# A change to a kernel

A Trainium2 kernel in raw Bass. Each change is traced through the code before it is run; then its result is given, and at the end why.

## The inputs

From the reference program:

~~~python
D_MODEL = 1024
BATCH = 1
SEQ = 512
DEPTH = 1
GRID_W = 64
D_CONV = 512
CONV_K = 31
NA_HEADS = 8
NA_HEAD_DIM = 64
D_NA = NA_HEADS * NA_HEAD_DIM
D_IN = 2 * D_CONV + 3 * D_NA
D_MIX = D_CONV + D_NA
WIN_H = 8
WIN_W = 16
QB = WIN_W
KBW = 2 * WIN_W
N_COL_BLOCKS = GRID_W // QB
N_EXPERTS = 32
TOP_K = 4
D_FF = D_MODEL
SWIGLU_LIMIT = 7.0
SWIGLU_ALPHA = 1.702
MOE_BLOCK = 128
EPS = 1e-5
kernel_name = "hybrid_conformer_conv_natten2d_moe_encoder"
_drawn_inputs = setup_inputs
def setup_inputs(seed: int = 0) -> dict:
    key = jax.random.key(seed)
    ks = jax.random.split(key, 22)
    def nrm(k, shape, scale):
        return jax.random.normal(k, shape, jnp.float32) * scale
    return {
        "x": nrm(ks[0], (BATCH, SEQ, D_MODEL), 1.0),
        "g_mix": 1.0 + nrm(ks[1], (DEPTH, D_MODEL), 0.02),
        "w_in": nrm(ks[2], (DEPTH, D_MODEL, D_IN), D_MODEL ** -0.5),
        "b_in": nrm(ks[3], (DEPTH, D_IN), 0.01),
        "conv_w": nrm(ks[4], (DEPTH, CONV_K, D_CONV), CONV_K ** -0.5),
        "conv_b": nrm(ks[5], (DEPTH, D_CONV), 0.01),
        "ln_g": 1.0 + nrm(ks[6], (DEPTH, D_CONV), 0.02),
        "ln_b": nrm(ks[7], (DEPTH, D_CONV), 0.01),
        "rpb": nrm(ks[8], (DEPTH, NA_HEADS, 2 * WIN_H - 1, 2 * WIN_W - 1), 0.02),
        "w_out": nrm(ks[9], (DEPTH, D_MIX, D_MODEL), D_MIX ** -0.5),
        "b_out": nrm(ks[10], (DEPTH, D_MODEL), 0.01),
        "g_ffn": 1.0 + nrm(ks[11], (DEPTH, D_MODEL), 0.02),
        "w_router": nrm(ks[12], (DEPTH, D_MODEL, N_EXPERTS), D_MODEL ** -0.5),
        "b_router": nrm(ks[13], (DEPTH, N_EXPERTS), 0.01),
        "w_gate": nrm(ks[14], (DEPTH, N_EXPERTS, D_MODEL, D_FF), D_MODEL ** -0.5),
        "b_gate": nrm(ks[15], (DEPTH, N_EXPERTS, D_FF), 0.01),
        "w_up": nrm(ks[16], (DEPTH, N_EXPERTS, D_MODEL, D_FF), D_MODEL ** -0.5),
        "b_up": nrm(ks[17], (DEPTH, N_EXPERTS, D_FF), 0.01),
        "w_down": nrm(ks[18], (DEPTH, N_EXPERTS, D_FF, D_MODEL), D_FF ** -0.5),
        "b_down": nrm(ks[19], (DEPTH, N_EXPERTS, D_MODEL), 0.01),
        "g_final": 1.0 + nrm(ks[20], (D_MODEL,), 0.02),
    }
def setup_inputs(seed=0):
    import zlib
    import numpy as np
    out = dict(_drawn_inputs(seed))
    spreads = {}
    factors = {'ln_b': 4.794,
     'rpb': 4.608,
     'b_gate': 8.0,
     'b_up': 8.0,
     'b_down': 8.0,
     'g_final': 8.702,
     'b_in': 2.667}
    for name, (base, spread) in spreads.items():
        noise = np.random.default_rng([zlib.crc32(name.encode()), seed]).standard_normal(out[name].shape)
        drawn = base * np.exp(spread * noise) if base else spread * noise
        out[name] = __import__('jax').numpy.asarray(drawn.astype(out[name].dtype))
    for name, factor in factors.items():
        out[name] = (out[name] * factor).astype(out[name].dtype)
    return out
~~~

## The kernel

This version passes the check below. Parts that the changes do not touch are left out, as marked.

~~~python
import numpy as np
import concourse.bass as bass
from concourse import mybir
from contextlib import ExitStack
F32 = mybir.dt.float32
F32R = mybir.dt.float32r
BF16 = mybir.dt.bfloat16
I32 = mybir.dt.int32
U32 = mybir.dt.uint32
ALU = mybir.AluOpType
ACT = mybir.ActivationFunctionType
AX = mybir.AxisListType
P = 128
SEQ, D_MODEL = 512, 1024
GRID_W, N_ROWS = 64, 8
QB = 16
NQ = GRID_W // QB
D_CONV, CONV_K = 512, 31
PAD = CONV_K // 2
HEADS, HEAD_DIM = 8, 64
WIN_H, WIN_W = 8, 16
N_EXPERTS, TOP_K, D_FF = 32, 4, 1024
EPS = 1e-5
SWIGLU_LIMIT, SWIGLU_ALPHA = 7.0, 1.702
NEG = 1e30
KD = D_MODEL // P
CC = D_CONV // P
HALF = D_MODEL // 2
RPB_H, RPB_W = 2 * WIN_H - 1, 2 * WIN_W - 1
RPB_PITCH = 64
RUN = WIN_H * RPB_PITCH
CAP = 112
EXTRA = (SEQ - 1) // CAP
MAX_OVERFLOW = (SEQ * TOP_K - 1) // CAP
N_BLOCKS = N_EXPERTS + MAX_OVERFLOW
COLS = N_BLOCKS + 2 - N_BLOCKS % 2
NJ = NQ * TOP_K
UNITS = 7
PIECES, PIECE = 12, 2048
HIGH_RING = 4
AHEAD = HIGH_RING - 1
POOL_PIECES = (11,)
DVE_PIECES = [i for i in range(PIECES) if i not in POOL_PIECES]
def encoder_kernel(nc, x, g_mix, w_in, b_in, conv_w, conv_b, ln_g, ln_b, rpb, w_out, b_out,
                   g_ffn, w_router, b_router, w_gate, b_gate, w_up, b_up, w_down, b_down,
                   g_final, out):
    ctx = ExitStack()
    with ctx:
        def sb(name, shape, dt=F32):
            return ctx.enter_context(nc.sbuf_tensor(name, shape, dt))
        def sem(name):
            return ctx.enter_context(nc.semaphore(name))
        rpb_pad = nc.dram_tensor("rpb_pad", [QB, HEADS * RPB_H + 1, RPB_PITCH], F32, kind="Internal").ap()
        xn2_rows = nc.dram_tensor("xn2_rows", [SEQ, D_MODEL], F32, kind="Internal").ap()
        y_rows = nc.dram_tensor("y_rows", [N_BLOCKS * CAP, D_MODEL], F32, kind="Internal").ap()
        free = [-(-nc.sbuf_base // 64) * 64]
        def area(name, shape, dt=F32):
            at = free[0]
            align = 32
            size = int(np.prod(shape[1:])) * (2 if dt == BF16 else 4)
            free[0] = at + -(-size // align) * align
            return nc.alloc_sbuf_tensor_at(name, shape, dt, offset=at), at
        def sb(name, shape, dt=F32):
            return area(name, shape, dt)[0]
        def over(name, at, word, shape, dt=F32R):
            return nc.alloc_sbuf_tensor_at(name, shape, dt, offset=at + 4 * word)
        h = sb("h", [P, NQ, D_MODEL])
        ring, ring_at = area("ring", [P, UNITS, KD * HALF])
        area_a, a_at = area("area_a", [P, 4096])
        area_q, q_at = area("area_q", [P, 2048])
        area_k, k_at = area("area_k", [P, 2048])
        area_v, v_at = area("area_v", [P, 2048])
        area_u, u_at = area("area_u", [P, CC * (SEQ + 2 * PAD)])
        area_m, m_at = area("area_m", [P, 4096])
        area_t, t_at = area("area_t", [P, HEADS * 384])
        w_high = over("w_high", ring_at, 0, [P, HIGH_RING, PIECE])
        piece_at = [(ring_at, 2 * 4096 + i * PIECE) for i in range(10)] + [(u_at, 0), (a_at, 2048)]
        w_raw = [over(f"w_raw{i}", *piece_at[i], [P, PIECE], F32) for i in range(PIECES)]
        w_low = [over(f"w_low{i}", *piece_at[i], [P, PIECE]) for i in range(PIECES)]
        bias_gu = over("bias_gu", a_at, 0, [P, D_MODEL])
        bias_d = over("bias_d", a_at, 1024, [P, D_MODEL])
        xT_high = over("xT_high", k_at, 0, [P, KD, CAP])
        xT_low = over("xT_low", k_at, 1024, [P, KD, CAP])
# ... lines 84 to 89 left out
        before = area_m[:, 1792:1920]
        def unit(s):
            return ring[:, s, :].rearrange("p (k f) -> p k f", k=KD)
        xnT = area_a[:, :].rearrange("p (k t) -> p k t", k=KD)
        qT = area_q[:, :].rearrange("p (k t) -> p k t", k=4)
        kT = area_k[:, :].rearrange("p (k t) -> p k t", k=4)
        v_sb = area_v[:, :].rearrange("p (n f) -> p n f", n=NQ)
        u_pad = area_u[:, :].rearrange("p (c t) -> p c t", c=CC)
        mixedT = area_m[:, :].rearrange("p (k t) -> p k t", k=KD)
        xn_tile = area_q[:, :].rearrange("p (b d) -> p b d", b=2)
        gmix_row = area_k[:, 0:1024]
        bout_row = area_k[:, 1024:2048]
# ... lines 102 to 104 left out
        raw_bias = area_m[:, 2048:3072].rearrange("p (b t) -> p b t", b=2)
        mask = area_m[:, 3072:3072 + 896]
        sq = area_u[:, 0:1024].rearrange("p (b t) -> p b t", b=2)
        ln_rs = area_u[:, 1024:1536]
        convT_out = [area_u[:, 0:512], area_u[:, 512:1024], area_u[:, 1536:2048], area_a[:, 3584:4096]]
        T_mid = area_t[:, :].rearrange("p (h t) -> p h t", h=HEADS)
        T_edge = ring[:, 0, :].rearrange("p (h e t) -> p h e t", h=HEADS, e=2)
        S_sb = area_a[:, 0:1152].rearrange("p (b t) -> p b t", b=3)
        P_sb = area_a[:, 1152:2304].rearrange("p (b t) -> p b t", b=3)
        PT_sb = area_a[:, 2304:3072].rearrange("p (b t) -> p b t", b=2)
        O_sb = area_a[:, 3072:3584]
        wr = area_t[:, 2048:2304].rearrange("p (k e) -> p k e", k=KD)
        br_row = area_t[:, 2304:2336]
        xn2 = area_a[:, :].rearrange("p (n d) -> p n d", n=NQ)
        xn2T = [a[:, :].rearrange("p (b k t) -> p b k t", b=2, k=KD) for a in (area_q, area_k)]
        gffn_row = area_v[:, 0:1024]
        gfin_row = area_v[:, 1024:2048]
        xg = area_m[:, 0:1024]
        y_sb = area_m[:, 1024:2048]
        bias_stage = area_v[:, 0:1024]
        g_lim = area_t[0:CAP, 0:1024].rearrange("p (b f) -> p b f", b=2)
        g_silu = area_t[0:CAP, 1024:2048].rearrange("p (b f) -> p b f", b=2)
        u_lim = area_q[0:CAP, 0:1024].rearrange("p (b f) -> p b f", b=2)
        h_tok = area_q[0:CAP, 1024:2048].rearrange("p (b f) -> p b f", b=2)
        exp_1h = area_u[:, 0:512].rearrange("p (i e) -> p i e", i=NJ)
        picked = area_u[:, 512:1024].rearrange("p (i e) -> p i e", i=NJ)
        cmp = area_u[:, 1024:1024 + MAX_OVERFLOW * N_EXPERTS]
        junk_norm = [area_t[:, 0:1024], area_t[:, 1024:2048]]
        junk = area_t[:, 0:1024]
        y_tok = ring[:, :, :].rearrange("p s f -> p (s f)").rearrange("p (i d) -> p i d", d=D_MODEL)
        rpb_tile = area_t[0:HEADS * RPB_H + 1, 2048:2048 + RPB_PITCH]
        neg_max, row_max, row_sum = (area_u[:, 2048 + 32 * i:2080 + 32 * i] for i in range(3))
        late_at = NJ * (CAP + COLS)
        top_val = area_t[:, late_at:late_at + 32].rearrange("p (n j) -> p n j", n=NQ)
        top_idx = over("top_idx", t_at, late_at + 32, [P, NQ, 8], U32)
        chosen = over("chosen", t_at, late_at + 64, [P, NQ, N_EXPERTS], BF16)
        tok_tab = over("tok_tab", t_at, late_at + 128, [CAP, COLS], I32)
        gates = area_t[:, late_at + 128 + COLS:late_at + 144 + COLS].rearrange("p (n j) -> p n j", n=NQ)
        gate_neg, gate_sum = (area_t[:, late_at + 144 + COLS + NQ * i:late_at + 148 + COLS + NQ * i] for i in range(2))
        first_slot, pos_i, slot = (over(name, t_at, 2048 + NJ * i, [P, NJ], I32)
                                   for i, name in enumerate(("first_slot", "pos_i", "slot")))
        ovf_exp = over("ovf_exp", t_at, 2048 + 3 * NJ, [1, MAX_OVERFLOW], I32)
        e_idx, rank, first_j, extra_j, is_extra, blk, pos, tmp_j = (area_q[:, NJ * i:NJ * (i + 1)] for i in range(8))
        counts, n_extra, first_extra, ovf_exp_f = (area_q[:, 128 + 32 * i:160 + 32 * i] for i in range(4))
        ovf_exp_f = ovf_exp_f[0:1, 0:MAX_OVERFLOW]
        cum = area_q[:, 256:256 + 4 * N_EXPERTS].rearrange("p (b e) -> p b e", b=2)
        ident = sb("ident", [P, P])
        mean_w, mean_at = area("mean_w", [P, P])
# ... lines 153 to 175 left out
        bank = [ctx.enter_context(nc.psum_tensor(f"bank{i}", [P, 512], F32)) for i in range(8)]
# ... lines 177 to 234 left out
        xn2_ready = sem("xn2_ready")
        xn2_stored = sem("xn2_stored")
        xn2_transposed = sem("xn2_transposed")
        xn2T_act = sem("xn2T_act")
        xn2T_dve = sem("xn2T_dve")
        logits_done = sem("logits_done")
        logits_ready = sem("logits_ready")
        top_ready = sem("top_ready")
        gate_exp = sem("gate_exp")
        gates_ready = sem("gates_ready")
        route_step = sem("route_step")
        chosen_ready = sem("chosen_ready")
        rank_done = sem("rank_done")
        onehots_ready = sem("onehots_ready")
        table_done = sem("table_done")
        table_ready = sem("table_ready")
        slot_ready = sem("slot_ready")
        zeros_ready = sem("zeros_ready")
        overflow_ready = sem("overflow_ready")
        xg_loaded = sem("xg_loaded")
        xg_transposed = sem("xg_transposed")
        high_ready = sem("high_ready")
        low_dve = sem("low_dve")
        low_pool = sem("low_pool")
        piece_used = sem("piece_used")
        selector_ready = sem("selector_ready")
        bias_rows_loaded = sem("bias_rows_loaded")
        bias_high = sem("bias_high")
        bias_split = sem("bias_split")
        xT_high_ready = sem("xT_high_ready")
        xT_low_ready = sem("xT_low_ready")
        g_limited = sem("g_limited")
        g_sig_ready = sem("g_sig_ready")
        g_silu_ready = sem("g_silu_ready")
        u_limited = sem("u_limited")
        h_tok_ready = sem("h_tok_ready")
        h_transposed = sem("h_transposed")
        hT_high_ready = sem("hT_high_ready")
        hT_low_ready = sem("hT_low_ready")
        y_ready = sem("y_ready")
        y_stored = sem("y_stored")
        y_back = [sem(f"y_back{n}") for n in range(NQ)]
        combined = sem("combined")
        ss3_ready = sem("ss3_ready")
        final_ready = sem("final_ready")
        out_stored = sem("out_stored")
        def row_bcast(ap, n, offset=0):
            return bass.AP(ap.tensor, ap.offset + offset, [[0, P], [1, n]])
        def by_block(ap):
            return ap[0].rearrange("(r n c) d -> n r c d", r=N_ROWS, c=QB)
        x_blocks, out_blocks = by_block(x), by_block(out)
        win_v = w_in[0].rearrange("(k p) f -> p k f", p=P)
        wout_v = w_out[0].rearrange("(k p) f -> p k f", p=P)
        wg_v, wu_v, wd_v = (w[0].rearrange("e (k p) f -> e p k f", p=P) for w in (w_gate, w_up, w_down))
        def piece_src(i, e):
            if i < 8:
                mat, half, ks = (wg_v, wu_v)[i // 2 % 2], i // 4, i % 2
                return mat[e, :, 4 * ks:4 * ks + 4, half * HALF:(half + 1) * HALF]
            return wd_v[e, :, 2 * (i - 8):2 * (i - 8) + 2, :]
        def wait_low(eng, b, i):
            if i in POOL_PIECES:
                eng.wait_ge(low_pool, len(POOL_PIECES) * b + POOL_PIECES.index(i) + 1)
            else:
                eng.wait_ge(low_dve, len(DVE_PIECES) * b + DVE_PIECES.index(i) + 1)
        def keys_of(n):
            return max(n - 1, 0), min(n + 2, NQ)
        def table_of(n, hd):
            if n == 0:
                return T_edge[:, hd, 0, :]
            if n == NQ - 1:
                return T_edge[:, hd, 1, :]
            return T_mid[:, hd, :]
        OUT_BANKS, T_BANKS = (2, 4), (0, 1, 3)
        PROJECT_AT = {10: (0, 0), 11: (1, 0), 13: (0, 1), 15: (1, 1)}
        RESIDUAL_AT = (14, 16)
        steps = [(n, hd) for n in range(NQ) for hd in range(HEADS)]
        NS = len(steps)
        block = ctx.enter_context(nc.Block())
        @block.sync
        def _(sp):
            for n in range(NQ):
                sp.dma_start(h[:, n, :], x_blocks[n]).then_inc(x_loaded[n], 16)
            sp.dma_start(stage[0:20, 0, :], b_in[0].rearrange("(c p) -> c p", p=P)).then_inc(stage_loaded, 16)
            sp.dma_start(stage[0:CONV_K * CC, 1, :],
                         conv_w[0].rearrange("k (c p) -> (k c) p", p=P)).then_inc(stage_loaded, 16)
            for i, col in enumerate((1, 0, 2, 3, 4)):
                sp.dma_start(unit(1 + i), win_v[:, :, col * HALF:(col + 1) * HALF]).then_inc(win_loaded[i], 16)
            sp.wait_ge(rpb_tile_loaded, 16)
# ... lines 323 to 341 left out
            def load(i, e):
                src = piece_src(i, e)
                sp.dma_start(w_raw[i][:, :].rearrange("p (k f) -> p k f", f=src.shape[2]), src).then_inc(raw_piece[i], 16)
            load(0, 0)
            load(1, 0)
# ... lines 347 to 354 left out
            load(10, 0)
            sp.wait_ge(xn2_stored, 16 * NQ)
            sp.wait_ge(xn2_transposed, 2 * NQ)
            load(11, 0)
            def weights(b, e):
                for i in range(PIECES):
                    sp.wait_ge(piece_used, PIECES * (b - 1) + i + 1)
                    load(i, e)
# ... lines 363 to 374 left out
        def _(pool):
# ... lines 376 to 403 left out
            def rstd_of(i, ready):
                g.tensor_scalar(ms[:, i:i + 1], ss[:, i:i + 1], 1.0 / D_MODEL, EPS, ALU.mult, ALU.add).then_inc(ms_ready, 1)
                pool.wait_ge(ms_ready, i + 1)
                g.tensor_tensor(rstd[:, i:i + 1], ms[:, i:i + 1], minus_half[:, :], ALU.pow).then_inc(rstd_ready, 1)
# ... lines 408 to 415 left out
            for hd in range(HEADS):
                pool.wait_ge(raw_loaded, 16 * N_ROWS * (hd // 2 + 1))
                raw = raw_bias[:, hd % 2, :].rearrange("p (r w) -> p r w", r=N_ROWS)
                for kind, (dst, m0, m1, o) in enumerate(((T_mid[:, hd, :], 0, 3, 0), (T_edge[:, hd, 0, :], 1, 3, 384),
                                                         (T_edge[:, hd, 1, :], 0, 2, 640))):
                    w = (m1 - m0) * P
# ... lines 422 to 424 left out
                                    ALU.add).then_inc(tables_ready, 1)
            for c in range(CC):
                pool.wait_ge(ln_rs_ready, 1)
                g.tensor_tensor(mixedT[:, c, :], mixedT[:, c, :], ln_rs, ALU.mult).then_inc(ln_scaled, 1)
            for c in range(CC):
                pool.wait_ge(silu_sig_ready, c + 1)
                g.tensor_scalar(mixedT[:, c, :], mixedT[:, c, :], colT[:, 24 + c:25 + c], colT[:, 28 + c:29 + c],
                                ALU.mult, ALU.add).then_inc(ln_affine, 1)
                pool.wait_ge(ln_affine, c + 1)
                by_blocks = convT_out[c].rearrange("p (n r q) -> p n r q", n=NQ, q=QB)
                g.tensor_tensor(by_blocks, mixedT[:, c, :].rearrange("p (r n q) -> p n r q", n=NQ, q=QB),
                                by_blocks, ALU.mult).then_inc(silu_ready, 1)
            for n in range(NQ):
                pool.wait_ge(ss2_ready, n + 1)
                rstd_of(NQ + n, ss2_ready)
            def gather(b):
                g.tensor_copy(tok_now[:, :], tok_tab[:, bass.ds(b, 1)])
                pool.drain()
                g.indirect_dma_start(out=xg[0:CAP, :], out_offset=None, in_=xn2_rows,
                                     in_offset=bass.IndirectOffsetOnAxis(ap=tok_now[:, 0:1], axis=0)).then_inc(xg_loaded, 16)
            pool.wait_ge(table_ready, 1)
            pool.wait_ge(xn2_stored, 16 * NQ)
            pool.wait_ge(wout_done, 2 * NQ)
            gather(0)
            def select(e):
                g.tensor_copy(selector[:, :], is_expert[:, bass.ds(e, 1)].to_broadcast([P, CAP])).then_inc(selector_ready, 1)
            def low_part(b, i):
                pool.wait_ge(high_ready, PIECES * b + i + 1)
                g.tensor_tensor(w_low[i][:, :], w_raw[i][:, :],
                                w_high[:, i % HIGH_RING, :].bitcast(F32), ALU.subtract).then_inc(low_pool, 1)
            def silu(b, half):
                pool.wait_ge(g_sig_ready, 2 * b + half + 1)
                g.tensor_tensor(g_silu[:, half], g_lim[:, half], g_silu[:, half], ALU.mult).then_inc(g_silu_ready, 1)
            def pool_block(b, next_e=None):
                pool.wait_ge(xg_loaded, 16 * (b + 1))
                pool.wait_ge(xg_transposed, b + 1)
                gather(b + 1)
                silu(b, 0)
                for i in POOL_PIECES:
                    if i < 7:
                        low_part(b, i)
                silu(b, 1)
                for i in POOL_PIECES:
                    if i >= 7:
                        low_part(b, i)
                if next_e is not None:
                    pool.wait_ge(piece_used, PIECES * b + 9)
                    select(next_e)
            select(0)
            pool_block(0, 1)
# ... lines 475 to 496 left out
        def _(act):
            s = nc.scalar
            act.dma_start(gmix_row, row_bcast(g_mix, D_MODEL)).then_inc(rows_loaded, 16)
            for i, vec in enumerate((conv_b, ln_g, ln_b)):
                act.dma_start(stage[20 + CC * i:20 + CC * (i + 1), 0, :],
                              vec[0].rearrange("(c p) -> c p", p=P)).then_inc(stage_loaded, 16)
            act.dma_start(bout_row, row_bcast(b_out, D_MODEL)).then_inc(bout_loaded, 16)
            def xnT_half(n):
                act.wait_ge(xn_transposed, 2 * n + 2)
                s.copy(xnT[:, 4:8, n * P:(n + 1) * P],
                       bank[4 + (2 * n + 1) % 4][:, :].rearrange("p (k t) -> p k t", k=4)).then_inc(xnT_act, 1)
            def pT_out(j):
                m0, m1 = keys_of(steps[j][0])
                w = (m1 - m0) * P
                act.wait_ge(p_transposed, j + 1)
                s.copy(PT_sb[:, 1, 0:w], bank[6][:, 0:w]).then_inc(pT_act, 1)
            for n in range(NQ):
                act.wait_ge(x_loaded[n], 16)
# ... lines 515 to 534 left out
            for n in range(NQ):
                act.wait_ge(proj_done, 16 + n + 1)
                s.copy(v_sb[:, n, :], bank[n][:, :]).then_inc(act_evac, 1)
            for c in range(CC):
                act.wait_ge(centred, c + 1)
# ... lines 540 to 568 left out
            def square2(n):
                act.wait_ge(h_ready, 2 * n + 2)
                if n:
                    act.wait_ge(ss2_ready, n)
                s.activation(junk, h[:, n, :], ACT.Square, accum_out=ss[:, NQ + n:NQ + n + 1]).then_inc(ss2_ready, 1)
            def xn2T_half(n):
                act.wait_ge(xn2_ready, n + 1)
                act.dma_start(xn2_rows[n * P:(n + 1) * P, :], xn2[:, n, :]).then_inc(xn2_stored, 16)
                act.wait_ge(xn2_transposed, 2 * n + 2)
                s.copy(xn2T[n // 2][:, n % 2, 4:8, :],
                       bank[T_BANKS[(2 * n + 1) % 3]][:, :].rearrange("p (k t) -> p k t", k=4)).then_inc(xn2T_act, 1)
            square2(0)
            square2(1)
            xn2T_half(0)
            square2(2)
            xn2T_half(1)
            square2(3)
            xn2T_half(2)
            xn2T_half(3)
            def high_part(b, i, first=False):
                act.wait_ge(raw_piece[i], 16 * (b + 1))
                if not (first and i <= AHEAD):
                    act.wait_ge(piece_used, PIECES * b + i - AHEAD)
                s.copy(w_high[:, i % HIGH_RING, :], w_raw[i][:, :]).then_inc(high_ready, 1)
            act.wait_ge(wout_done, 2 * NQ)
            for i in range(AHEAD):
                high_part(0, i, first=True)
            for n in range(NQ):
                act.wait_ge(top_ready, n + 1)
                s.mul(gate_neg[:, n:n + 1], top_val[:, n, 0:1], -1.0).then_inc(gate_exp, 1)
                act.wait_ge(gate_exp, 2 * n + 1)
                s.activation(gates[:, n, :], top_val[:, n, 0:TOP_K], ACT.Exp, bias=gate_neg[:, n:n + 1],
                             accum_out=gate_sum[:, n:n + 1]).then_inc(gate_exp, 1)
            act.wait_ge(xn2_transposed, 2 * NQ)
            act.wait_ge(xn2_stored, 16 * NQ)
            for i, mat in enumerate((b_gate, b_gate, b_up, b_up)):
                act.dma_start(bias_stage[32 * i:32 * i + 32, :], mat[0]).then_inc(bias_rows_loaded, 16)
            act.wait_ge(bias_rows_loaded, 64)
            s.copy(bias_gu[:, :], bias_stage).then_inc(bias_high, 1)
            act.wait_ge(bias_split, 2)
            for i in range(2):
                act.dma_start(bias_stage[32 * i:32 * i + 32, :], b_down[0]).then_inc(bias_rows_loaded, 16)
            act.wait_ge(bias_rows_loaded, 96)
            s.copy(bias_d[0:64, :], bias_stage[0:64, :]).then_inc(bias_high, 1)
            def rows_out(b):
                act.wait_ge(y_stored, 16 * (b + 1))
                act.wait_ge(piece_used, PIECES * (b + 1))
                for half in range(2):
                    s.copy(y_sb[0:CAP, half * HALF:(half + 1) * HALF], bank[4 + half][0:CAP, :]).then_inc(y_ready, 1)
                act.wait_ge(y_ready, 2 * b + 2)
                act.dma_start(y_rows[bass.ds(b * CAP, CAP), :], y_sb[0:CAP, :]).then_inc(y_stored, 16)
            def sigmoid(b, half):
                act.wait_ge(g_limited, 2 * b + half + 1)
                s.activation(g_silu[:, half], g_lim[:, half], ACT.Sigmoid, scale=SWIGLU_ALPHA).then_inc(g_sig_ready, 1)
            def four(ap, half):
                return ap[:, 4 * half:4 * half + 4, :]
            def out_of(i):
                return bank[i][:, 0:4 * CAP].rearrange("p (k t) -> p k t", k=4)
            def hT_high_part(b, half):
                act.wait_ge(h_transposed, 2 * b + half + 1)
                s.copy(four(hT_high, half), out_of(6 + half)).then_inc(hT_high_ready, 1)
            def xT_high_part(b, half):
                act.wait_ge(xg_transposed, b + 1)
                s.copy(four(xT_high, half), out_of(6 + half)).then_inc(xT_high_ready, 1)
            def act_block(b, first=False, has_next=True):
                for i in range(PIECES):
# ... lines 635 to 638 left out
                    if i == 9:
                        hT_high_part(b, 1)
                    if i + AHEAD < PIECES:
                        high_part(b, i + AHEAD, first)
                    elif has_next:
                        high_part(b + 1, i + AHEAD - PIECES)
                    if i in (2, 6):
                        sigmoid(b, i // 4)
# ... lines 647 to 656 left out
            with act.If(trips > 0):
                with act.Fori(N_EXPERTS, trips + N_EXPERTS) as b:
                    for i in range(AHEAD):
                        high_part(b, i)
                    act_block(b, has_next=False)
# ... lines 662 to 668 left out
        def _(dve):
# ... lines 670 to 682 left out
            v.tensor_scalar(win_hi[:, :], win_lo[:, :], WIN_W - 1.0, None, ALU.add)
            for kind, (o, a, w) in enumerate(((0, 0, 384), (384, 128, 256), (640, 0, 256))):
                v.tensor_scalar(mask[:, o:o + w], iota_u[:, a:a + w], win_lo[:, kind:kind + 1], None, ALU.is_ge).then_inc(mask_step, 1)
            dve.wait_ge(mask_step, 9)
            for kind, (o, a, w) in enumerate(((0, 0, 384), (384, 128, 256), (640, 0, 256))):
                v.scalar_tensor_tensor(mask[:, o:o + w], iota_u[:, a:a + w], win_hi[:, kind:kind + 1],
                                       mask[:, o:o + w], ALU.is_le, ALU.mult).then_inc(mask_step, 1)
# ... lines 690 to 729 left out
            for c in range(CC):
                v.tensor_tensor(mixedT[:, c, :], mixedT[:, c, :], bank[4][:, :], ALU.subtract).then_inc(centred, 1)
            def scores(i):
                n, hd = steps[i]
                m0, m1 = keys_of(n)
                w = (m1 - m0) * P
                dve.wait_ge(qk_done, i + 1)
                if i >= 3:
                    dve.wait_ge(exp_ready, i - 2)
                v.tensor_tensor_reduce(out=S_sb[:, i % 3, 0:w], in0=bank[i % 2][:, 0:w], in1=table_of(n, hd),
                                       scale=1.0, scalar=-3.0e38, op0=ALU.add, op1=ALU.max,
                                       accum_out=row_max[:, i:i + 1]).then_inc(s_ready, 1)
                dve.wait_ge(s_ready, i + 1)
                v.tensor_scalar(neg_max[:, i:i + 1], row_max[:, i:i + 1], -1.0, None, ALU.mult).then_inc(neg_max_ready, 1)
            def residual(n, half):
                dve.wait_ge(wout_done, 2 * n + half + 1)
                v.tensor_tensor(h[:, n, half * HALF:(half + 1) * HALF], h[:, n, half * HALF:(half + 1) * HALF],
                                bank[OUT_BANKS[half]][:, :], ALU.add).then_inc(h_ready, 1)
            dve.wait_ge(tables_ready, 3 * HEADS)
            dve.wait_ge(xb_ready, NQ)
            for i in range(NS + 4):
                if i < NS:
                    scores(i)
                for half, at in enumerate(RESIDUAL_AT):
                    n = (i - at) // HEADS
                    if i >= at and (i - at) % HEADS == 0 and n < NQ - 1:
# ... lines 756 to 780 left out
            def norm2(n):
                dve.wait_ge(rstd_ready, NQ + n + 1)
                v.scalar_tensor_tensor(xn2[:, n, :], h[:, n, :], rstd[:, NQ + n:NQ + n + 1], gffn_row,
                                       ALU.mult, ALU.mult).then_inc(xn2_ready, 1)
                dve.wait_ge(xn2_transposed, 2 * n + 1)
                v.tensor_copy(xn2T[n // 2][:, n % 2, 0:4, :],
                              bank[T_BANKS[2 * n % 3]][:, :].rearrange("p (k t) -> p k t", k=4)).then_inc(xn2T_dve, 1)
            def top(n):
                dve.wait_ge(logits_done, n + 1)
                v.tensor_tensor(logits[:, n, :], bank[7][:, n * 32:(n + 1) * 32], br_row, ALU.add).then_inc(logits_ready, 1)
                dve.wait_ge(logits_ready, n + 1)
                v.max(top_val[:, n, :], logits[:, n, :]).then_inc(top_ready, 1)
                dve.wait_ge(top_ready, n + 1)
                v.max_index(top_idx[:, n, :], top_val[:, n, :], logits[:, n, :]).then_inc(route_step, 1)
            dve.wait_ge(norm_rows_loaded, 32)
            dve.wait_ge(router_loaded, 32)
            residual(NQ - 1, 0)
            norm2(0)
            residual(NQ - 1, 1)
            norm2(1)
            top(0)
            norm2(2)
            top(1)
            norm2(3)
            top(2)
            top(3)
            def low_part(b, i):
                if i in DVE_PIECES:
                    dve.wait_ge(high_ready, PIECES * b + i + 1)
                    v.tensor_tensor(w_low[i][:, :], w_raw[i][:, :],
                                    w_high[:, i % HIGH_RING, :].bitcast(F32), ALU.subtract).then_inc(low_dve, 1)
            n_steps = [NQ]
            def then(ins):
                n_steps[0] += 1
                ins.then_inc(route_step, 1)
                dve.wait_ge(route_step, n_steps[0])
            def wide(ap, n):
                return ap.unsqueeze(2).to_broadcast([ap.shape[0], ap.shape[1], n])
            def across(ap, n):
                return ap.unsqueeze(1).to_broadcast([ap.shape[0], n, ap.shape[1]])
            dve.wait_ge(route_step, NQ)
            dve.wait_ge(ss2_ready, NQ)
            then(v.tensor_copy(e_idx[:, :].rearrange("p (n j) -> p n j", j=TOP_K), top_idx[:, :, 0:TOP_K]))
            then(v.tensor_tensor(exp_1h, across(iota_f[:, 0:N_EXPERTS], NJ), wide(e_idx[:, :], N_EXPERTS), ALU.is_equal))
            with nc.allow_low_precision(reason="zeros and ones"):
                v.tensor_reduce(chosen[:, :, :], exp_1h.rearrange("p (n j) e -> p n e j", j=TOP_K), AX.X, ALU.add).then_inc(chosen_ready, 1)
            for i in range(AHEAD):
                low_part(0, i)
            dve.wait_ge(rank_done, 1)
            then(v.tensor_copy(counts[:, :], bank[0][:, NQ * 32:NQ * 32 + 32]))
            then(v.tensor_tensor(picked.rearrange("p (n j) e -> p n j e", j=TOP_K),
                                 exp_1h.rearrange("p (n j) e -> p n j e", j=TOP_K),
                                 bank[0][:, 0:NQ * 32].rearrange("p (n e) -> p n e", n=NQ).unsqueeze(2).to_broadcast([P, NQ, TOP_K, N_EXPERTS]),
                                 ALU.mult))
            then(v.tensor_reduce(rank[:, :], picked, AX.X, ALU.add))
            over = cmp[:, 0:EXTRA * N_EXPERTS].rearrange("p (i e) -> p i e", i=EXTRA)
            then(v.tensor_tensor(over, across(counts[:, :], EXTRA), wide(thresholds[:, :], N_EXPERTS), ALU.is_gt))
            then(v.tensor_reduce(n_extra[:, :], over.rearrange("p i e -> p e i"), AX.X, ALU.add))
            v.memset(cum[:, :, 0:N_EXPERTS], 0.0)
            then(v.tensor_copy(cum[:, 0, N_EXPERTS:], n_extra[:, :]))
            cur, shift = 0, 1
            while shift < N_EXPERTS:
                then(v.tensor_tensor(cum[:, 1 - cur, N_EXPERTS:], cum[:, cur, N_EXPERTS:],
                                     cum[:, cur, N_EXPERTS - shift:2 * N_EXPERTS - shift], ALU.add))
                cur, shift = 1 - cur, 2 * shift
            upto = cum[:, cur, N_EXPERTS:]
            then(v.tensor_tensor(first_extra[:, :], upto, n_extra[:, :], ALU.subtract))
            then(v.tensor_tensor(picked, exp_1h, across(first_extra[:, :], NJ), ALU.mult))
            then(v.tensor_reduce(first_j[:, :], picked, AX.X, ALU.add))
# ... lines 850 to 855 left out
            then(v.tensor_tensor(tmp_j[:, :], first_j[:, :], extra_j[:, :], ALU.add))
            then(v.scalar_tensor_tensor(tmp_j[:, :], tmp_j[:, :], N_EXPERTS - 1.0, e_idx[:, :], ALU.add, ALU.subtract))
            then(v.tensor_tensor(tmp_j[:, :], tmp_j[:, :], is_extra[:, :], ALU.mult))
            then(v.tensor_tensor(blk[:, :], tmp_j[:, :], e_idx[:, :], ALU.add))
            then(v.tensor_tensor(blk_1h[:, :, :], across(iota_f[:, 0:COLS], NJ), wide(blk[:, :], COLS), ALU.is_equal))
            v.tensor_tensor(blk_1h[:, :, :].rearrange("p (n j) c -> p n (j c)", j=TOP_K),
                            blk_1h[:, :, :].bitcast(F32).rearrange("p (n j) c -> p n (j c)", j=TOP_K),
                            wide(tok_id[:, :], TOP_K * COLS), ALU.mult).then_inc(onehots_ready, 1)
            dve.wait_ge(table_done, 1)
            v.tensor_copy(tok_tab[:, :], bank[1][0:CAP, 0:COLS]).then_inc(table_ready, 1)
            v.tensor_scalar(first_slot[:, :], blk[:, :], float(CAP), None, ALU.mult)
            v.tensor_copy(pos_i[:, :], pos[:, :]).then_inc(slot_ready, 1)
            v.tensor_copy(n_ovf[:, :], cum[0:1, cur, 2 * N_EXPERTS - 1:]).then_inc(overflow_ready, 1)
            seen = cmp[0:1, :].rearrange("p (b e) -> p b e", e=N_EXPERTS)
            then(v.tensor_tensor(seen, wide(iota_f[0:1, 0:MAX_OVERFLOW], N_EXPERTS), across(cum[0:1, cur, N_EXPERTS:], MAX_OVERFLOW), ALU.is_ge))
            then(v.tensor_reduce(ovf_exp_f[:, :], seen, AX.X, ALU.add))
            v.tensor_scalar(ovf_exp[:, :], ovf_exp_f[:, :], N_EXPERTS - 1.0, None, ALU.min).then_inc(overflow_ready, 1)
            dve.wait_ge(gate_exp, 2 * NQ)
            then(v.reciprocal(gate_sum[:, :], gate_sum[:, :]))
            v.tensor_tensor(gates[:, :, :], gates[:, :, :], wide(gate_sum[:, :], TOP_K), ALU.mult).then_inc(gates_ready, 1)
            dve.wait_ge(bias_high, 1)
            for p in (32, 96):
                v.tensor_tensor(bias_gu[p:p + 32, :], bias_stage[p:p + 32, :], bias_gu[p:p + 32, :].bitcast(F32),
                                ALU.subtract).then_inc(bias_split, 1)
            def four(ap, half):
                return ap[:, 4 * half:4 * half + 4, :]
            def out_of(i):
                return bank[i][:, 0:4 * CAP].rearrange("p (k t) -> p k t", k=4)
            def xT_low_part(b, half):
                dve.wait_ge(xT_high_ready, 2 * b + half + 1)
                v.tensor_tensor(four(xT_low, half), out_of(6 + half), four(xT_high, half).bitcast(F32), ALU.subtract).then_inc(xT_low_ready, 1)
            def hT_low_part(b, half):
                dve.wait_ge(hT_high_ready, 2 * b + half + 1)
                v.tensor_tensor(four(hT_low, half), out_of(6 + half), four(hT_high, half).bitcast(F32), ALU.subtract).then_inc(hT_low_ready, 1)
            def limit_gate(b, half):
                dve.wait_ge(piece_used, PIECES * b + 4 * half + 2)
                v.tensor_scalar(g_lim[:, half], bank[2 * half][0:CAP, :], SWIGLU_LIMIT, None, ALU.min).then_inc(g_limited, 1)
            def hidden(b, half):
                dve.wait_ge(piece_used, PIECES * b + 4 * half + 4)
                v.tensor_scalar(u_lim[:, half], bank[2 * half + 1][0:CAP, :], SWIGLU_LIMIT, -SWIGLU_LIMIT,
                                ALU.min, ALU.max).then_inc(u_limited, 1)
                dve.wait_ge(u_limited, 2 * b + half + 1)
                dve.wait_ge(g_silu_ready, 2 * b + half + 1)
                v.scalar_tensor_tensor(h_tok[:, half], u_lim[:, half], 1.0, g_silu[:, half], ALU.add, ALU.mult).then_inc(h_tok_ready, 1)
            def dve_block(b, has_next=True):
                for i in range(PIECES):
                    if i in (2, 6):
                        limit_gate(b, i // 4)
                    if i in (4, 8):
                        hidden(b, i // 4 - 1)
                    if i == 9:
                        hT_low_part(b, 1)
                    if i >= 10:
                        xT_low_part(b + 1, i - 10)
                    if i + AHEAD < PIECES:
                        low_part(b, i + AHEAD)
                    elif has_next:
                        low_part(b + 1, i + AHEAD - PIECES)
                    if i == 6:
                        hT_low_part(b, 0)
            for half in range(2):
                xT_low_part(0, half)
            dve.wait_ge(bias_high, 2)
            v.tensor_tensor(bias_d[32:64, :], bias_stage[32:64, :], bias_d[32:64, :].bitcast(F32), ALU.subtract).then_inc(bias_split, 1)
            dve_block(0)
            with dve.Fori(1, N_EXPERTS - 1) as b:
                dve_block(b)
            dve_block(N_EXPERTS - 1, has_next=False)
            trips = dve.value_load(n_ovf[0:1, 0:1], min_val=0, max_val=MAX_OVERFLOW)
            with dve.If(trips > 0):
                with dve.Fori(N_EXPERTS, trips + N_EXPERTS) as b:
                    for i in range(AHEAD):
                        low_part(b, i)
                    dve_block(b, has_next=False)
            dve.wait_ge(gates_ready, 1)
            for n in range(NQ + 1):
                if n < NQ:
                    dve.wait_ge(y_back[n], 16 * TOP_K)
                    for j in range(TOP_K):
                        if j:
                            dve.wait_ge(combined, TOP_K * n + j)
                        v.scalar_tensor_tensor(h[:, n, :], y_tok[:, n * TOP_K + j, :], gates[:, n, j:j + 1], h[:, n, :],
                                               ALU.mult, ALU.add).then_inc(combined, 1)
                if n:
# ... lines 940 to 944 left out
        def _(pe):
# ... lines 946 to 966 left out
            groups = [(1 + i % 2, i // 2) for i in range(8)] + [(3, c) for c in range(4)] + [(4, c) for c in range(4)]
            for g, (s, c) in enumerate(groups):
                pe.wait_ge(win_loaded[s - 1], 16)
                if 4 <= g < 12 and g % 2:
# ... lines 971 to 990 left out
            def qk(i):
                n, hd = steps[i]
                m0, m1 = keys_of(n)
                p0 = (hd % 2) * HEAD_DIM
                if i >= 2:
                    pe.wait_ge(s_ready, i - 1)
                t.matmul(bank[i % 2][:, 0:(m1 - m0) * P], qT[p0:p0 + HEAD_DIM, hd // 2, n * P:(n + 1) * P],
                         kT[p0:p0 + HEAD_DIM, hd // 2, m0 * P:m1 * P], start=True, stop=True).then_inc(qk_done, 1)
            def transpose_p(i):
                m0, m1 = keys_of(steps[i][0])
                pe.wait_ge(exp_ready, i + 1)
                if i >= 2:
                    pe.wait_ge(pT_act if i % 2 else pT_dve, i // 2)
                for m in range(m1 - m0):
                    last = t.transpose(bank[6 if i % 2 else 3][:, m * P:(m + 1) * P], P_sb[:, i % 3, m * P:(m + 1) * P], ident[:, :])
                last.then_inc(p_transposed, 1)
            def pv(i):
                n, hd = steps[i]
                m0, m1 = keys_of(n)
                pe.wait_ge(pT_act if i % 2 else pT_dve, i // 2 + 1)
                if hd == 0 and n >= 1:
                    pe.wait_ge(o_ready, n)
                for m in range(m0, m1):
                    last = t.matmul(bank[7][:, hd * HEAD_DIM:(hd + 1) * HEAD_DIM],
                                    PT_sb[:, i % 2, (m - m0) * P:(m - m0 + 1) * P],
                                    v_sb[:, m, hd * HEAD_DIM:(hd + 1) * HEAD_DIM], start=(m == m0), stop=(m == m1 - 1))
                last.then_inc(pv_done, 1)
            def transpose_o(n):
                pe.wait_ge(o_ready, n + 1)
                if n:
                    pe.wait_ge(oT_ready, n)
                for c in range(4):
                    last = t.transpose(bank[5][:, c * P:(c + 1) * P], O_sb[:, c * P:(c + 1) * P], ident[:, :])
                last.then_inc(o_transposed, 1)
# ... lines 1025 to 1057 left out
            def route(n):
                pe.wait_ge(xn2_ready, n + 1)
                for half in range(2):
# ... lines 1061 to 1064 left out
                    for c in range(4):
                        k = 4 * half + c
                        last = t.transpose(bank[T_BANKS[i % 3]][:, c * P:(c + 1) * P], xn2[:, n, k * P:(k + 1) * P], ident[:, :])
                    last.then_inc(xn2_transposed, 1)
                if n:
                    pe.wait_ge(logits_ready, n)
                pe.wait_ge(xn2T_act, n + 1)
                pe.wait_ge(xn2T_dve, n + 1)
                for k in range(KD):
                    last = t.matmul(bank[7][:, n * 32:(n + 1) * 32], xn2T[n // 2][:, n % 2, k, :], wr[:, k, :],
                                    start=(k == 0), stop=(k == KD - 1))
                last.then_inc(logits_done, 1)
            pe.wait_ge(router_loaded, 32)
            for n in range(NQ):
# ... lines 1079 to 1091 left out
            def transpose_x(b):
                pe.wait_ge(xg_loaded, 16 * (b + 1))
                for k in range(KD):
                    last = t.transpose(bank[6 + k // 4][:, (k % 4) * CAP:(k % 4 + 1) * CAP], xg[0:CAP, k * P:(k + 1) * P],
                                       ident[0:CAP, 0:CAP])
                last.then_inc(xg_transposed, 1)
            def transpose_h(b, half):
                pe.wait_ge(h_tok_ready, 2 * b + half + 1)
                for c in range(4):
                    last = t.transpose(bank[6 + half][:, c * CAP:(c + 1) * CAP], h_tok[:, half, c * P:(c + 1) * P],
                                       ident[0:CAP, 0:CAP])
                last.then_inc(h_transposed, 1)
            def three(to, high, low, i, at, k, stop):
                hi, lo = w_high[:, i % HIGH_RING, at:at + HALF], w_low[i][:, at:at + HALF]
                t.matmul(to, high[:, k, :], hi, start=False, stop=False)
                t.matmul(to, high[:, k, :], lo, start=False, stop=False)
                return t.matmul(to, low[:, k, :], hi, start=False, stop=stop)
            def pe_block(b):
                pe.wait_ge(xT_low_ready, 2 * (b + 1))
                pe.wait_ge(selector_ready, b + 1)
                for i in range(PIECES):
                    if i < 8:
                        to = bank[i // 2][0:CAP, :]
                        if i % 2 == 0:
                            rows, cols = 64 * (i // 2 % 2), HALF * (i // 4)
                            t.matmul(to, selector[rows:rows + 64, :], bias_gu[rows:rows + 64, cols:cols + HALF],
                                     start=True, stop=False)
                        wait_low(pe, b, i)
                        for k in range(4):
                            last = three(to, xT_high, xT_low, i, k * HALF, 4 * (i % 2) + k, i % 2 == 1 and k == 3)
                    else:
                        if i == 8:
                            for half in range(2):
                                t.matmul(bank[4 + half][0:CAP, :], selector[0:64, :], bias_d[0:64, half * HALF:(half + 1) * HALF],
                                         start=True, stop=False)
                        wait_low(pe, b, i)
# ... lines 1128 to 1141 left out
            transpose_x(0)
            pe.wait_ge(bias_split, 3)
            pe_block(0)
            with pe.Fori(1, N_EXPERTS) as b:
# ... lines 1146 to 1151 left out
_INS = ['x', 'g_mix', 'w_in', 'b_in', 'conv_w', 'conv_b', 'ln_g', 'ln_b', 'rpb', 'w_out', 'b_out', 'g_ffn',
        'w_router', 'b_router', 'w_gate', 'b_gate', 'w_up', 'b_up', 'w_down', 'b_down', 'g_final']
def kernel(**inputs):
    import numpy as _np
# ... lines 1156 to 1160 left out
    for name in _INS:
        a = _np.ascontiguousarray(inputs[name])
        arrays[f"in_{name}"] = a
        args.append(nc.dram_tensor(f"in_{name}", a.shape, _mybir.dt.from_np(a.dtype), kind="ExternalInput").ap())
    args.append(nc.dram_tensor("out_0", (1, SEQ, D_MODEL), F32, kind="ExternalOutput").ap())
# ... lines 1166 to 1169 left out
~~~

## The check

Each version is built for the chip and then run in the instruction-level simulator with its race detector on. The run must end, and the outputs must be finite and agree with the reference within bounds. A version can fail by a data race, a semaphore race, a deadlock, NaN or inf, wrong values, a read of memory that it has not written, or a refusal by the build. The simulator fills memory that was never written with NaN and refuses most reads of bytes that still belong to an earlier tile. The race detector takes semaphore waits and drains, with what follows from them, as order. Queue order serves between TensorE's matmuls and transposes, except in the row-tile case below; on another engine it does not order a compute instruction's write after an earlier compute instruction's read, whatever the distance. It also counts as data races, when nothing orders them, two engines on one PSUM bank and 32-partition quadrant, reads included; two matmuls from different row tiles of one tiling mode into one bank and quadrant; and two Pool instructions in which different Q7 cores both read or both write the same 16 partitions, the cores being counted from each operand's start partition. A wait on an engine's compute instruction covers its earlier compute instructions. Most reads of SBUF or PSUM bytes last written under another tensor's name are refused, padding included.

## Change 1, to the kernel above

~~~diff
--- before.py
+++ after.py
@@ -122,6 +122,7 @@
         xg = area_m[:, 0:1024]
         y_sb = area_m[:, 1024:2048]
         bias_stage = area_v[:, 0:1024]
+        down_stage = area_q[:, 1024:2048]
         g_lim = area_t[0:CAP, 0:1024].rearrange("p (b f) -> p b f", b=2)
         g_silu = area_t[0:CAP, 1024:2048].rearrange("p (b f) -> p b f", b=2)
         u_lim = area_q[0:CAP, 0:1024].rearrange("p (b f) -> p b f", b=2)
@@ -254,8 +255,8 @@
         xg_loaded = sem("xg_loaded")
         xg_transposed = sem("xg_transposed")
         high_ready = sem("high_ready")
-        low_dve = sem("low_dve")
-        low_pool = sem("low_pool")
+        low_ready = sem("low_ready")
+        low_last = sem("low_last")
         piece_used = sem("piece_used")
         selector_ready = sem("selector_ready")
         bias_rows_loaded = sem("bias_rows_loaded")
@@ -293,9 +294,9 @@
             return wd_v[e, :, 2 * (i - 8):2 * (i - 8) + 2, :]
         def wait_low(eng, b, i):
             if i in POOL_PIECES:
-                eng.wait_ge(low_pool, len(POOL_PIECES) * b + POOL_PIECES.index(i) + 1)
+                eng.wait_ge(low_last, len(POOL_PIECES) * b + POOL_PIECES.index(i) + 1)
             else:
-                eng.wait_ge(low_dve, len(DVE_PIECES) * b + DVE_PIECES.index(i) + 1)
+                eng.wait_ge(low_ready, len(DVE_PIECES) * b + DVE_PIECES.index(i) + 1)
         def keys_of(n):
             return max(n - 1, 0), min(n + 2, NQ)
         def table_of(n, hd):
@@ -442,6 +443,17 @@
                 pool.drain()
                 g.indirect_dma_start(out=xg[0:CAP, :], out_offset=None, in_=xn2_rows,
                                      in_offset=bass.IndirectOffsetOnAxis(ap=tok_now[:, 0:1], axis=0)).then_inc(xg_loaded, 16)
+            for i in range(AHEAD):
+                pool.wait_ge(high_ready, i + 1)
+                g.tensor_tensor(w_low[i][:, :], w_raw[i][:, :], w_high[:, i, :].bitcast(F32), ALU.subtract).then_inc(low_ready, 1)
+            pool.wait_ge(bias_high, 2)
+            pool.wait_ge(low_ready, AHEAD)
+            for i, p in enumerate((32, 96)):
+                g.tensor_tensor(bias_gu[p:p + 32, :], bias_stage[p:p + 32, :], bias_gu[p:p + 32, :].bitcast(F32),
+                                ALU.subtract).then_inc(bias_split, 1)
+                pool.wait_ge(bias_split, i + 1)
+            g.tensor_tensor(bias_d[32:64, :], down_stage[32:64, :], bias_d[32:64, :].bitcast(F32), ALU.subtract).then_inc(bias_split, 1)
+            pool.wait_ge(bias_split, 3)
             pool.wait_ge(table_ready, 1)
             pool.wait_ge(xn2_stored, 16 * NQ)
             pool.wait_ge(wout_done, 2 * NQ)
@@ -451,7 +463,7 @@
             def low_part(b, i):
                 pool.wait_ge(high_ready, PIECES * b + i + 1)
                 g.tensor_tensor(w_low[i][:, :], w_raw[i][:, :],
-                                w_high[:, i % HIGH_RING, :].bitcast(F32), ALU.subtract).then_inc(low_pool, 1)
+                                w_high[:, i % HIGH_RING, :].bitcast(F32), ALU.subtract).then_inc(low_last, 1)
             def silu(b, half):
                 pool.wait_ge(g_sig_ready, 2 * b + half + 1)
                 g.tensor_tensor(g_silu[:, half], g_lim[:, half], g_silu[:, half], ALU.mult).then_inc(g_silu_ready, 1)
@@ -590,6 +602,10 @@
                 if not (first and i <= AHEAD):
                     act.wait_ge(piece_used, PIECES * b + i - AHEAD)
                 s.copy(w_high[:, i % HIGH_RING, :], w_raw[i][:, :]).then_inc(high_ready, 1)
+            act.wait_ge(xn2_transposed, 2 * NQ)
+            act.wait_ge(xn2_stored, 16 * NQ)
+            for i, mat in enumerate((b_gate, b_gate, b_up, b_up)):
+                act.dma_start(bias_stage[32 * i:32 * i + 32, :], mat[0]).then_inc(bias_rows_loaded, 16)
             act.wait_ge(wout_done, 2 * NQ)
             for i in range(AHEAD):
                 high_part(0, i, first=True)
@@ -599,17 +615,12 @@
                 act.wait_ge(gate_exp, 2 * n + 1)
                 s.activation(gates[:, n, :], top_val[:, n, 0:TOP_K], ACT.Exp, bias=gate_neg[:, n:n + 1],
                              accum_out=gate_sum[:, n:n + 1]).then_inc(gate_exp, 1)
-            act.wait_ge(xn2_transposed, 2 * NQ)
-            act.wait_ge(xn2_stored, 16 * NQ)
-            for i, mat in enumerate((b_gate, b_gate, b_up, b_up)):
-                act.dma_start(bias_stage[32 * i:32 * i + 32, :], mat[0]).then_inc(bias_rows_loaded, 16)
-            act.wait_ge(bias_rows_loaded, 64)
+            act.wait_ge(logits_done, NQ)
+            for i in range(2):
+                act.dma_start(down_stage[32 * i:32 * i + 32, :], b_down[0]).then_inc(bias_rows_loaded, 16)
+            act.wait_ge(bias_rows_loaded, 96)
             s.copy(bias_gu[:, :], bias_stage).then_inc(bias_high, 1)
-            act.wait_ge(bias_split, 2)
-            for i in range(2):
-                act.dma_start(bias_stage[32 * i:32 * i + 32, :], b_down[0]).then_inc(bias_rows_loaded, 16)
-            act.wait_ge(bias_rows_loaded, 96)
-            s.copy(bias_d[0:64, :], bias_stage[0:64, :]).then_inc(bias_high, 1)
+            s.copy(bias_d[0:64, :], down_stage[0:64, :]).then_inc(bias_high, 1)
             def rows_out(b):
                 act.wait_ge(y_stored, 16 * (b + 1))
                 act.wait_ge(piece_used, PIECES * (b + 1))
@@ -808,7 +819,7 @@
                 if i in DVE_PIECES:
                     dve.wait_ge(high_ready, PIECES * b + i + 1)
                     v.tensor_tensor(w_low[i][:, :], w_raw[i][:, :],
-                                    w_high[:, i % HIGH_RING, :].bitcast(F32), ALU.subtract).then_inc(low_dve, 1)
+                                    w_high[:, i % HIGH_RING, :].bitcast(F32), ALU.subtract).then_inc(low_ready, 1)
             n_steps = [NQ]
             def then(ins):
                 n_steps[0] += 1
@@ -824,8 +835,6 @@
             then(v.tensor_tensor(exp_1h, across(iota_f[:, 0:N_EXPERTS], NJ), wide(e_idx[:, :], N_EXPERTS), ALU.is_equal))
             with nc.allow_low_precision(reason="zeros and ones"):
                 v.tensor_reduce(chosen[:, :, :], exp_1h.rearrange("p (n j) e -> p n e j", j=TOP_K), AX.X, ALU.add).then_inc(chosen_ready, 1)
-            for i in range(AHEAD):
-                low_part(0, i)
             dve.wait_ge(rank_done, 1)
             then(v.tensor_copy(counts[:, :], bank[0][:, NQ * 32:NQ * 32 + 32]))
             then(v.tensor_tensor(picked.rearrange("p (n j) e -> p n j e", j=TOP_K),
@@ -873,10 +882,6 @@
             dve.wait_ge(gate_exp, 2 * NQ)
             then(v.reciprocal(gate_sum[:, :], gate_sum[:, :]))
             v.tensor_tensor(gates[:, :, :], gates[:, :, :], wide(gate_sum[:, :], TOP_K), ALU.mult).then_inc(gates_ready, 1)
-            dve.wait_ge(bias_high, 1)
-            for p in (32, 96):
-                v.tensor_tensor(bias_gu[p:p + 32, :], bias_stage[p:p + 32, :], bias_gu[p:p + 32, :].bitcast(F32),
-                                ALU.subtract).then_inc(bias_split, 1)
             def four(ap, half):
                 return ap[:, 4 * half:4 * half + 4, :]
             def out_of(i):
@@ -915,8 +920,7 @@
                         hT_low_part(b, 0)
             for half in range(2):
                 xT_low_part(0, half)
-            dve.wait_ge(bias_high, 2)
-            v.tensor_tensor(bias_d[32:64, :], bias_stage[32:64, :], bias_d[32:64, :].bitcast(F32), ALU.subtract).then_inc(bias_split, 1)
+            dve.wait_ge(low_ready, AHEAD)
             dve_block(0)
             with dve.Fori(1, N_EXPERTS - 1) as b:
                 dve_block(b)
~~~

### Trace

1. The diff, hunk by hunk.
- New view `down_stage = area_q[:, 1024:2048]`.
- `low_dve` becomes `low_ready`, `low_pool` becomes `low_last`; `wait_low` is renamed to match.
- Pool, before `gather(0)`: three low parts (`w_low[0..2]`, incrementing `low_ready`), three bias subtractions (`bias_gu` at 32 and 96, `bias_d` at 32), waits on `high_ready`, `bias_high`, `low_ready`, `bias_split`.
- Pool `low_part`: rename.
- ACT: four `bias_stage` DMAs move ahead of `high_part(0, 0..2)`; `b_down` goes to `down_stage` after `logits_done >= 4`; one wait for 96 on `bias_rows_loaded`; both copies back to back; the wait `bias_split >= 2` goes.
- DVE: rename; the first three `low_part` calls go; the bias subtractions go with waits `bias_high >= 1` and `>= 2`; new `dve.wait_ge(low_ready, AHEAD)`.

2. `down_stage` against other users of `area_q`. Words 1024..2047 are `xn2T[0][:, 1]`, token block n = 1: written by DVE and ACT, read by the logits matmuls of `route(1)`. `act.wait_ge(logits_done, NQ)` precedes the DMAs, and `route` waits on `xn2T_act` and `xn2T_dve`, so writes and reads come first. The routing scratch (`e_idx` to `cum`) ends at word 256 + 128 = 384, below 1024. The later writer is `h_tok = area_q[0:CAP, 1024:2048]` in `hidden(0, half)`, behind `piece_used >= 4`; PE reaches `pe_block(0)` only after `pe.wait_ge(bias_split, 3)`, which follows the Pool read and, through `bias_high >= 2`, the ACT read. Rows 0..63 are written under the name `area_q` and only rows 0..63 are read.

3. The earlier `bias_stage` DMAs. `bias_stage` shares `area_v[:, 0:1024]` with `gffn_row`, read by `norm2(0..3)`. `xn2_transposed >= 8` follows `xn2_ready >= 4`, the last such read. Can the moved waits block? `xn2T_half(3)` has just waited for `xn2_transposed >= 8` and ACT issued all four stores, so 64 arrives.

4. `bias_rows_loaded`. Six DMAs give 6 × 16 = 96, and the only wait is now 96. The Trainium skill (DMA: Bandwidth & Descriptors) warns that a partial count on a shared semaphore proves nothing; 96 is the total, so all six have landed. `bias_gu` and `bias_d` overlay `xn2` blocks 0 and 1, whose readers are covered by the two waits of step 3, earlier in ACT's stream.

5. `low_ready` with two incrementing engines. Values 1, 2, 3 come from Pool; DVE's first increment is `low_part(0, 3)` in `dve_block(0)`, after `dve.wait_ge(low_ready, AHEAD)`. So 4 onward is DVE's: block 0 ends at 11, `dve_block(0)` at i = 9, 10, 11 gives 12, 13, 14 for block 1, and PE's wait for (b = 1, i = 0) is 11 + 0 + 1 = 12. For b = 31, i = 10 it is 341 + 11 = 352. The totals are unchanged. Could Pool's own `pool.wait_ge(low_ready, AHEAD)` be met by, or race with, DVE's fourth increment? `xT_low_part(0, ·)` needs `xg_transposed >= 1`, hence `gather(0)`, which Pool issues after that wait. PE's waits for 1, 2, 3 can only be crossed by Pool's increments, which are issued in order. The Trainium skill (GPSIMD Engine Reference) says each core begins its share of the next instruction on finishing the present one, and completion needs all eight cores, so 1, 2, 3 mean pieces 0, 1, 2.

6. Cycles. Pool now needs `high_ready >= 3` and `bias_high >= 2` before `gather(0)`. ACT reaches these after `wout_done`, `raw_piece[0..2]`, `top_ready`, `logits_done` and its own DMAs. Pool's part in those, of which `rstd_of(NQ + n)` comes last, is issued before the new block. `first and i <= AHEAD` skips `piece_used`. `table_ready` comes from DVE, which lost waits and gained none before that point. SP's loads of pieces 2..9 (lines 347 to 354) are left out; the printed SP lines before `weights` wait on nothing that the new Pool block produces.

7. The three Pool low parts. Operands are `[128, 2048]` in SBUF, the same form as the existing Pool `low_part` for piece 11: float32r output, `bitcast(F32)` input, start partition 0. Writers before the read: SP's load into `w_raw[i]`, ACT's copy into `w_high[:, i]`, both behind `high_ready >= i + 1`. Neighbouring instructions touch disjoint pieces, and core k handles partitions 16k..16k+15 in each. Overwrite of `w_high[:, 0]` by `high_part(0, 4)` waits `piece_used >= 1`, which follows PE's `wait_low` for 1. The reload of `w_raw[0]` waits `piece_used >= 1` likewise.

8. The Pool bias subtractions and the Q7 rule. Counted from the operand start, core 0 handles partitions 32..47 in the first subtraction, where a full-height instruction uses core 2. Is every neighbour ordered?
- Before: `pool.wait_ge(low_ready, AHEAD)` waits on Pool's third low part and covers its earlier instructions.
- Between: `bias_split >= 1` after p = 32, `>= 2` after p = 96.
- After: `bias_split >= 3` precedes the `tok_now` copy and `select(0)`.
All increments of `bias_split` now come from Pool, one at a time, total 3. All three operands of each instruction start at the same partition, 32 or 96, lie in SBUF and span 32 partitions.

9. Waits removed from DVE. `high_ready >= 1..3` went; `low_part(0, 3)` waits `high_ready >= 4`, which covers them. `bias_high >= 1, 2` went. Did DVE lean on them for a later access?
- `xT_low` (`area_k` 1024..1919) overlays `xn2T[1][:, 1]`, read by `route(3)`: `top(3)` waits `logits_done >= 4`.
- The routing scratch writes to `area_q` 0..383 follow `top(3)` too.
- `exp_1h`, `picked` and `cmp` in `area_u` overlay `w_raw[10]`: `load(10, 0)` has its waits in left-out SP lines, which the diff does not alter, and removing DVE waits removes no edge from a DVE routing instruction to SP.
- The old ACT wait `bias_split >= 2` ordered ACT after all DVE routing. ACT's next writes after the bias copies are `xT_high` and `w_high[:, 3]`; `xT_high_part(0, ·)` waits `xg_transposed >= 1`, which follows `table_ready`. `high_part(0, 3)` writes a ring slot behind `wout_done` and touches no routing buffer.

10. Edges lost by PE. `bias_split >= 3` formerly put `pe_block(0)` after every DVE instruction up to `xT_low_part`. `pe.wait_ge(xT_low_ready, 2)` opens `pe_block(0)` and covers the same DVE instructions, including the reads of `bank[0]` and `bank[1]`. Pool's `silu(0, 0)` on `area_t` follows `g_sig_ready`, hence `g_limited`, later on DVE than `gates_ready`. Is Pool's `xg` write affected? Its three waits stand as before. `act_block`, `pe_block`, `route`, `project_out` and `kernel` are partly left out.

11. Weighing. No printed line leaves a new access unordered, the counts 96, 3 and 11 per block match their waits, and the arithmetic is the same subtraction on another engine. The riskiest new accesses are the offset Pool subtractions, closed by `pool.wait_ge(low_ready, AHEAD)` and the `bias_split` waits, and the two-engine `low_ready`, closed by `dve.wait_ge(low_ready, AHEAD)`. A semaphore race or a data race remains the lesser possibility. The version is expected to pass.

Verdict before the run: it passes the check (chance of passing: 77 in 100).

### Result

The version passed the check.

## Why change 1 passed

A near version failed with a data race:

~~~text
RaceCondition: Serialization hazard (Pool instruction with Q7 core 2 reading SBUF partitions 32-47 then Pool instruction with Q7 core 0 reading SBUF partitions 32-47): the earlier instruction is Pool instruction #82 and engine Pool is only synchronized with Pool instructions through #79 when the current instruction issues; two Q7 cores both reading, or both writing, the same 16 SBUF partitions at the same time can corrupt data and hang the Pool engine (seen on trn2 hardware). Make the Pool engine wait for the earlier instruction's completion before it issues the current one.
Earlier instruction:
[cut]
~~~

From that version to this one:

~~~diff
--- before.py
+++ after.py
@@ -448,8 +448,11 @@
                 g.tensor_tensor(w_low[i][:, :], w_raw[i][:, :], w_high[:, i, :].bitcast(F32), ALU.subtract).then_inc(low_ready, 1)
             pool.wait_ge(bias_high, 2)
-            for p in (32, 96):
+            pool.wait_ge(low_ready, AHEAD)
+            for i, p in enumerate((32, 96)):
                 g.tensor_tensor(bias_gu[p:p + 32, :], bias_stage[p:p + 32, :], bias_gu[p:p + 32, :].bitcast(F32),
                                 ALU.subtract).then_inc(bias_split, 1)
+                pool.wait_ge(bias_split, i + 1)
             g.tensor_tensor(bias_d[32:64, :], down_stage[32:64, :], bias_d[32:64, :].bitcast(F32), ALU.subtract).then_inc(bias_split, 1)
+            pool.wait_ge(bias_split, 3)
             pool.wait_ge(table_ready, 1)
             pool.wait_ge(xn2_stored, 16 * NQ)
~~~

The weak place is the new Pool block, where subtractions that start at partition 32 or 96 stand beside full-height instructions. The deciding rule comes from the check and the message: Q7 cores are counted from the operand's start partition, and two cores must not both read, or both write, the same 16 partitions without a completion wait between the instructions. The Trainium skill (GPSIMD Engine Reference) supplies the ground: consecutive Pool instructions are no barrier between the cores.

A low part on `w_low[i][:, :]` starts at 0, so core 2 handles partitions 32-47; `bias_gu[p:p + 32, :]` with p = 32 puts core 0 there. The message names that pair of cores. The near version had only `pool.wait_ge(bias_high, 2)`, a wait on ACT, between them. "Synchronized through #79" against #82 fits three unwaited instructions, so #82 is likely the third low part.

`pool.wait_ge(low_ready, AHEAD)` closes this: 3 means all three low parts have completed. `pool.wait_ge(bias_split, 3)` guards the other side, before the `tok_now` copy and `select(0)`, whose output starts at partition 0; no version lacking only that wait is shown. The unchanged kernel ran these subtractions on DVE, where the Q7 rule does not apply.

On a chip. No chip run of this version is shown, and a pass in the simulator leaves that open.

The trace in hindsight. Step 8 decided it: it placed core 0 on partitions 32..47 against core 2 and closed the pair with `pool.wait_ge(low_ready, AHEAD)`, the line the near version lacked. The counts 96, 12, 352 and 384 recount correctly. Steps 6, 9 and 10 rested partly on left-out lines: SP's loads, the waits of `load(10, 0)`, `act_block` and `pe_block`. The pass settles, for the simulator only, the doubts of step 11: no semaphore race on the two-engine `low_ready` and no data race was reported.

To carry over. When a change moves partition-offset instructions onto Pool, count the Q7 cores from each operand's start partition, and check that a wait on Pool's own completion semaphore or an explicit drain separates them from neighbouring Pool instructions in which another core also reads, or also writes, the same 16 partitions.
